# A change to a kernel

A Trainium2 kernel in raw Bass. Each change is traced through the code before it is run; then its result is given, and at the end why.

## The inputs

From the reference program:

~~~python
D_MODEL = 1024
BATCH = 1
SEQ = 256
DEPTH = 2
N_MEM = 256
D_MIX = D_MODEL
CONV_HEADS = 4
CONV_DIM = D_MIX // 4
CONV_WIDTH = 3
REC_HEADS = 4
REC_DIM = D_MIX // 2
REC_HEAD_DIM = REC_DIM // REC_HEADS
REC_EXPAND = 128
REC_FDIM = REC_HEADS * REC_EXPAND
CHUNK = 64
POOL_DIM = D_MIX - CONV_DIM - REC_DIM
POOL_WINDOWS = (2, 4, 8, 16)
POOL_GROUP = POOL_DIM // len(POOL_WINDOWS)
D_IN = 3 * CONV_DIM + 2 * REC_FDIM + 2 * REC_DIM + POOL_DIM
CA_HEADS = 4
CA_HEAD_DIM = D_MODEL // CA_HEADS
D_FF = 2816
ALPHA = (2.0 * DEPTH) ** 0.25
BETA = (8.0 * DEPTH) ** -0.25
LN_EPS = 1e-5
RMS_EPS = 1e-6
GRID_W = 64
CTX_LEN = 256
N_MIXERS = 2
N_HEADS = 8
N_KV_HEADS = 2
HEAD_DIM = D_MODEL // N_HEADS
KV_REP = N_HEADS // N_KV_HEADS
QKV_DIM = (N_HEADS + 2 * N_KV_HEADS) * HEAD_DIM
Q_BLOCK = 128
WINDOW = 128
ROPE_THETA = 10000.0
NEG_INF = -1e30
N_WINDOW_LAYERS = DEPTH // N_MIXERS
PEER_HEADS = 8
PEER_TOPK = 16
N_KEYS = 128
N_EXPERTS = N_KEYS * N_KEYS
PEER_QDIM = 256
def setup_inputs(seed=0):
    out = dict(first_inputs(seed))
    for name, value in second_inputs(seed + 1).items():
        if name != "x":
            out[name + "_2"] = value
    return out
def setup_inputs(seed=0):
    import zlib
    import numpy as np
    out = dict(_drawn_inputs(seed))
    spreads = {}
    factors = {'rec_norm_g': 8.0,
     'pool_scale': 7.025,
     'norm1_gain_2': 8.0,
     'norm2_gain_2': 4.326,
     'q_norm_gain_2': 8.0,
     'k_norm_gain_2': 8.0,
     'attn_sinks_2': 8.0}
    for name, (base, spread) in spreads.items():
        noise = np.random.default_rng([zlib.crc32(name.encode()), seed]).standard_normal(out[name].shape)
        drawn = base * np.exp(spread * noise) if base else spread * noise
        out[name] = __import__('jax').numpy.asarray(drawn.astype(out[name].dtype))
    for name, factor in factors.items():
        out[name] = (out[name] * factor).astype(out[name].dtype)
    return out
~~~

## The kernel

This version passes the check below. Parts that the changes do not touch are left out, as marked.

~~~python
from contextlib import ExitStack, contextmanager
import numpy as np
import concourse.bass as bass
from concourse import mybir
F32 = mybir.dt.float32
BF16 = mybir.dt.bfloat16
U32 = mybir.dt.uint32
U8 = mybir.dt.uint8
ALU = mybir.AluOpType
ACT = mybir.ActivationFunctionType
AX = mybir.AxisListType.X
P = 128
D = 1024
KT = D // P
T = 256
NB = T // P
L = 2
# ... lines 18 to 36 left out
WR = 4
MIX_CHUNKS = 64
ADA_CHUNKS, QKV_CHUNKS, WO_CHUNKS, PQ_CHUNKS = 48, 12, 8, 16
# ... lines 40 to 42 left out
FIRST_ADA = 12
ROW_TILES = ADA_CHUNKS - FIRST_ADA
SECOND_CHUNKS = QKV_CHUNKS + WO_CHUNKS + PQ_CHUNKS
PQ_AT = QKV_CHUNKS + WO_CHUNKS
LAYER_1 = FIRST_ADA + SECOND_CHUNKS
# ... lines 48 to 53 left out
ROW_LOADS = (FIRST_ADA - WR + QKV_CHUNKS + WO_CHUNKS + 2 * PQ_CHUNKS) // WR + CTX_MOD_ROWS + 1
# ... lines 55 to 64 left out
QUERY_PARTS = (0, 2), (2, 4), (4, 8), (8, 12), (12, 16)
QUERY_BANKS = 0, 1, 0, 1, 0
SCORE_AT = 0, 512, 0, 1024, 1536
LAST_PART = len(QUERY_PARTS) - 1
AHEAD_CHUNKS = QUERY_PARTS[LAST_PART][0]
# ... lines 70 to 94 left out
CONSTS = dict(ident=128, mean_d=128, rot=128, cos=256, sin=256, rcount=512, restart=256,
# ... lines 96 to 99 left out
    at, out = 0, {}
# ... lines 101 to 104 left out
AHEAD = dict(chunk_done=WR, gate_done=2, up_done=2, down_done=2, row_used=GR, h_done=1, z_done=1, hidden_done=1)
class Lane:
    def __init__(self, eng, refills=()):
        self.eng, self.refills, self.loops, self.count = eng, refills, [], {}
    def begin(self, name):
        return 0 if name in self.refills else AHEAD.get(name, 0)
    def now(self, sem, back=0):
        v = self.count.setdefault(sem.name, self.begin(sem.name)) - back
        for reg, per in self.loops:
            if per.get(sem.name):
                v = reg * per[sem.name] + v
        return v
    def skip(self, sem, by):
        self.count[sem.name] = self.count.get(sem.name, self.begin(sem.name)) + by
# ... lines 119 to 121 left out
    def adds(self, sem, by=1):
        self.skip(sem, by)
        return by
# ... lines 125 to 135 left out
def program(nc, a, out):
    with ExitStack() as ctx:
        def sems(names):
            return [ctx.enter_context(nc.semaphore(n)) for n in names.split()]
# ... lines 140 to 144 left out
        (silu_done, hidden_done, resid_done, resid_pairs, mean_done, centred_done, square_done, square_pairs, var_done,
         std_done, scaled_done, h_done) = sems(
            "silu_done hidden_done resid_done resid_pairs mean_done centred_done square_done square_pairs var_done "
            "std_done scaled_done h_done")
# ... lines 149 to 160 left out
        (sq2_done, ms2_done, std2_done, norm2_done, mod2_done) = sems(
            "sq2_done ms2_done std2_done norm2_done mod2_done")
# ... lines 163 to 172 left out
        (mod_row_taken, mod_tm_in, row_step, row_summed) = sems("mod_row_taken mod_tm_in row_step row_summed")
# ... lines 174 to 186 left out
        def sb(name, cols, dt=F32):
            return ctx.enter_context(nc.sbuf_tensor(name, [P, cols], dt))
# ... lines 189 to 195 left out
        x_t = view(sb("x_t", KT * T), 0, KT, T)
# ... lines 197 to 215 left out
        first = sb("first", L * n_first)
# ... lines 217 to 242 left out
        ident, mean_d, rot = const("ident"), const("mean_d"), const("rot")
        cos, sin, restart, iota = const("cos"), const("sin"), const("restart"), const("iota")
        rcount = const("rcount", 2, T)
        ALL, FIRST_BLOCK, LAST_BLOCK = slice(0, T), slice(0, P), slice(P, T)
# ... lines 247 to 274 left out
        sq2 = view(arena, 0, KT, T)
# ... lines 276 to 304 left out
        top_iu = arena[:, 12544:12800].bitcast(U32).rearrange("p (j k) -> p j k", k=TOPK)
        cand2 = view(arena, 12800, PEER_H, TOPK * TOPK)
        onehot = [arena[:, at:at + D].bitcast(BF16).rearrange("p (h k a) -> p h k a", k=TOPK, a=TOPK)
                  for at in (8192, 12800)]
        pscore2 = view(arena, 14848, 2 * PEER_H, N_KEYS)
        products = [view(arena, 16896 + D * i, D) for i in range(2)]
        ada_row = [view(arena, at, 512) for at in (16896, 18532)]
        mod_row = view(arena, 6144, 512)
        row_acc = view(arena, 6656, 512)
        mod_tm = view(mem_tile, 6 * T, P)
        mod_rows = nc.dram_tensor("mod_rows", (2, ADA_CHUNKS * P), F32, kind="Internal").ap()
        ps_a = ctx.enter_context(nc.psum_tensor("ps_a", [P, 2048], F32))
        ps_b = ctx.enter_context(nc.psum_tensor("ps_b", [P, 1024], F32))
        ps_c = ctx.enter_context(nc.psum_tensor("ps_c", [P, 512], F32))
        ps_d = ctx.enter_context(nc.psum_tensor("ps_d", [P, 512], F32))
        acc_t = view(ps_a, 0, KT, T)
        def query_place(l, i):
            return (l * N_PAIRS + 1 + i) % PAIRS
        block = ctx.enter_context(nc.Block())
        @block.sync
# ... lines 325 to 331 stand in the diff
                turns = n // WR
                per = {f"weights_{s}": 16 for s in range(WR)}
                if turns > 2:
                    with sp.loop(turns, chunk_done=WR, **per) as i:
                        for s in range(WR):
# ... lines 337 to 343 stand in the diff
                    fw[:, ft % 2, part, :],
                    a["ffn"][bass.ds(tile, 1), part, :, :].rearrange("a p c -> (a p) c")).then_inc(
                    ff_in[part][ft % 2], sp.adds(ff_in[part][ft % 2], 16))
            chunk_loads(a["second_w"], 0, WR)
            for s in range(WR):
                eng.dma_start(rows[:, GR - WR + s, :], a["second_w"][WR + s]).then_inc(early_in[s], 16)
            eng.dma_start(consts[:, :], a["consts"]).then_inc(consts_in, 16)
            eng.dma_start(ctx_t, a["ctx_t"]).then_inc(ctx_in, 16)
            chunk_loads(a["second_w"], 2 * WR, FIRST_ADA - 2 * WR)
            eng.dma_start(first[:, :], a["vecs1"]).then_inc(first_in, 16)
            eng.dma_start(subk, a["subk"]).then_inc(subk_in, 16)
            def mod_row_loads(i):
                chunk_loads(a["second_w"], LAYER_1 + WR * ROW_AT[i], WR)
            chunk_loads(a["second_w"], FIRST_ADA, QKV_CHUNKS)
            mod_row_loads(0)
            chunk_loads(a["second_w"], FIRST_ADA + QKV_CHUNKS, WO_CHUNKS)
            mod_row_loads(1)
            chunk_loads(a["second_w"], FIRST_ADA + PQ_AT, PQ_CHUNKS)
            eng.dma_start(masks_u32[:, :], a["masks"]).then_inc(x_mem_masks_in, 16)
            eng.dma_start(x_t, a["x_t"]).then_inc(x_mem_masks_in, 16)
            eng.dma_start(mem_t, a["mem_t"]).then_inc(x_mem_masks_in, 16)
            chunk_loads(a["second_w"], FIRST_ADA + PQ_AT, PQ_CHUNKS)
# ... lines 366 to 369 left out
            for l in range(L):
                mix_at, row_at = l * MIX_CHUNKS, CTX_MOD_ROWS + 4 * l
                for w in range(2):
# ... lines 373 to 376 left out
                        mod_row_loads(row_at)
                    else:
                        chunk_loads(a["mix_w"], mix_at + (MIX_CHUNKS - WR), WR)
                        mod_row_loads(row_at + 1)
                        mod_row_loads(row_at + 2)
                    with sp.loop(FT_TURNS, **ff_turn) as i:
                        for ft in range(FT_STEP):
                            for part in range(3):
                                ff_loads(i * FT_STEP + (l * (2 * FT) + (w * FT + 2 + ft)), ft, part)
                    if w == 0:
                        chunk_loads(a["mix_w"], mix_at, MIX_CHUNKS - WR)
                    else:
                        mod_row_loads(row_at + 3)
            def query_loads(l, at, i0, i1):
                for i in range(i0, i1):
                    eng.dma_start(pairs[:, query_place(l, i), :, :],
                                  a["second_w"][at + PQ_AT + 2 * i:at + PQ_AT + 2 * i + 2].rearrange(
                                      "a p c -> p a c")).then_inc(query_in[i], 16)
            mod_row_loads(MOD_ROWS - 2)
            chunk_loads(a["second_w"], FIRST_ADA, 2 * WR)
# ... lines 397 to 404 stand in the diff
                eng.wait_ge(out_done, 16 * MOD_ROWS // 2)
            eng.dma_start(mod_tm[0:2 * ADA_CHUNKS, :], mod_rows.rearrange("c (j t) -> (c j) t", t=P)).then_inc(
                mod_tm_in, 16)
            chunk_loads(a["second_w"], FIRST_ADA + QKV_CHUNKS + WR, WO_CHUNKS - WR)
            chunk_loads(a["second_w"], FIRST_ADA + PQ_AT + AHEAD_CHUNKS, PQ_CHUNKS - AHEAD_CHUNKS)
            chunk_loads(a["second_w"], FIRST_ADA + QKV_CHUNKS, WO_CHUNKS + PQ_CHUNKS)
            chunk_loads(a["second_w"], LAYER_1 + ADA_CHUNKS, 4)
            eng.wait_ge(chunk_done, sp.now(chunk_done))
            eng.dma_start(window, a["window"]).then_inc(window_in, 16)
            eng.wait_ge(pair_used, N_PAIRS)
            query_loads(1, LAYER_1 + ADA_CHUNKS, 0, 4)
            chunk_loads(a["second_w"], LAYER_1 + ADA_CHUNKS + WR, QKV_CHUNKS - WR)
            query_loads(1, LAYER_1 + ADA_CHUNKS, 4, AHEAD_CHUNKS // 2)
            chunk_loads(a["second_w"], LAYER_1 + ADA_CHUNKS + QKV_CHUNKS, WO_CHUNKS)
            chunk_loads(a["second_w"], LAYER_1 + ADA_CHUNKS + PQ_AT + AHEAD_CHUNKS, PQ_CHUNKS - AHEAD_CHUNKS)
            chunk_loads(a["second_w"], LAYER_1 + ADA_CHUNKS + QKV_CHUNKS, WO_CHUNKS + PQ_CHUNKS)
            eng.wait_ge(x_final, sp.next(x_final, KT + (L * NB - 1) * KT))
            eng.dma_start(out[:, :, FIRST_BLOCK], x_t[:, :, FIRST_BLOCK]).then_inc(stored, 16)
            for k in range(0, KT, KT // 2):
                ks = slice(k, k + KT // 2)
                eng.wait_ge(x_final, sp.next(x_final, KT // 2))
                eng.dma_start(out[:, ks, LAST_BLOCK], x_t[:, ks, LAST_BLOCK]).then_inc(stored, 16)
            eng.wait_ge(stored, 48)
        @block.gpsimd
        def _(eng):
# ... lines 430 to 433 left out
            def gather(table, where, at=0, n=SLOTS):
                per = {f"rows_{s}": 32 for s in range(GR)}
                with po.loop(n // (2 * GR), row_used=2 * GR, idx_now_done=2, **per) as i:
                    for half in range(2):
                        eng.wait_ge(row_used, po.now(row_used, -1))
                        G.tensor_copy(
                            idx_now[:, half, :], where[:, bass.ds(i * (2 * GR) + (at + half * GR), GR)]).then_inc(
                                idx_now_done, po.adds(idx_now_done))
                        eng.wait_ge(idx_now_done, po.now(idx_now_done))
                        for s in range(GR):
                            eng.wait_ge(row_used, po.next(row_used))
                            pause()
                            G.indirect_dma_start(
                                rows[:, s, :], None, table,
                                bass.IndirectOffsetOnAxis(ap=idx_now[:, half, s:s + 1], axis=0)).then_inc(
# ... lines 449 to 462 left out
            with po.loop(L, idx_done=1, **slots) as l:
                eng.wait_ge(idx_done, po.next(idx_done))
                pause()
                gather(rows_of_tables, idx[:, bass.ds(l, 1), :].rearrange("p a s -> p (a s)"))
                gather(rows_of_tables, idx_v[:, bass.ds(l, 1), :].rearrange("p a s -> p (a s)"))
# ... lines 468 to 470 left out
            for l in range(L):
                for n in range(N_PAIRS):
# ... lines 473 to 478 left out
                    if 1 <= n <= AHEAD_CHUNKS // 2:
                        eng.wait_ge(query_used, po.next(query_used, 2))
                    slot = (l * N_PAIRS + n) % PAIRS
                    G.indirect_dma_start(
                        pairs[:, slot, :, :].rearrange("p c d -> p (c d)"), None, a["peer_uv"],
                        bass.IndirectOffsetOnAxis(ap=idx[:, b, s:s + 1], axis=0)).then_inc(
                            pairs_in[slot], po.adds(pairs_in[slot], 16))
        @block.tensor
        def _(eng):
# ... lines 488 to 492 left out
            def acc_groups(src, cols=ALL, ready=None, at=0):
                for j in range(KT):
                    w = chunk((j + at) % WR)
                    for k in range(KT):
                        if ready and j == 0:
                            ready(k)
                        ins = mm(acc_t[:, j, cols], w[:, k * P:(k + 1) * P], src[:, k, cols], start=k == 0,
                                 stop=k == KT - 1)
                    ins.then_inc(chunk_done, pe.adds(chunk_done))
            def fm_group(c, bank, src, act_ready=None, between=None):
                for t in range(2):
# ... lines 504 to 506 left out
                    for k in range(KT):
                        if t == 0 and act_ready:
                            act_ready(k)
                        ins = mm(bank[:, t * T:(t + 1) * T], w[:, k * P:(k + 1) * P], src[:, k, :],
                                 start=k == 0, stop=k == KT - 1)
                    ins.then_inc(chunk_done, pe.adds(chunk_done))
            def tm_group(c, bank, src):
                w = [chunk((c + t) % WR) for t in range(2)]
                for b in range(NB):
                    for k in range(KT):
                        ins = mm(bank[:, b * T:(b + 1) * T], src[:, k, b * P:(b + 1) * P],
# ... lines 518 to 520 left out
            def mean_of(src, bank, weights, ready, n_ready):
                for k in range(KT):
                    if k % (KT // n_ready) == 0:
                        eng.wait_ge(ready, pe.next(ready))
                    ins = mm(bank, weights, src[:, k, :], start=k == 0, stop=k == KT - 1)
                return ins
# ... lines 527 to 555 left out
            def mod_row_free():
                if pe.now(mod_row_taken):
                    eng.wait_ge(mod_row_taken, pe.now(mod_row_taken))
            def rms(cols=ALL):
                mean_of(sq2[:, :, cols], ps_c[:, cols], mean_d, sq2_done, 4).then_inc(ms2_done, pe.adds(ms2_done))
            def mod_ready(k):
                eng.wait_ge(mod2_done, pe.next(mod2_done))
            def qk_stats(n, g, rope):
# ... lines 564 to 566 left out
                mm(ps_a[:, D:D + 512], mean_d, view(arena, 9216 + 512 * g, 512), start=True, stop=True).then_inc(
# ... lines 568 to 574 left out
            def last_keys_values():
                for t in range(2):
                    for k in range(KT):
                        if t == 0:
                            mod_ready(k)
                        ins = mm(ps_b[:, t * T + P:(t + 1) * T], wring[:, t, k * P:(k + 1) * P], h2[:, k, LAST_BLOCK],
                                 start=k == 0, stop=k == KT - 1)
                    ins.then_inc(chunk_done, pe.adds(chunk_done))
                for k in range(KT):
                    ins = mm(ps_b[:, 512 + T:1024], h2[:, k, LAST_BLOCK],
# ... lines 585 to 587 left out
            def qkv(rope):
# ... lines 589 to 592 left out
                else:
                    fm_group(0, ps_b[:, 0:512], h2, mod_ready)
                    mod_row_free()
# ... lines 596 to 626 left out
            def half_weights(h, probs_h, over_h):
                eng.wait_ge(s_prob, pe.next(s_prob))
                for j in range(4):
                    for r in range(2):
                        at = j % 2 * T + r * P
                        ins = mm((ps_c, ps_d)[j // 2][:, at:at + P], probs_h[:, r, j * P:(j + 1) * P],
# ... lines 633 to 644 left out
            def block_attention(l):
# ... lines 646 to 656 left out
                if l == 0:
                    mod_row_free()
# ... lines 659 to 666 left out
            def attention(blocks, windowed, units=NB * GROUPS):
# ... lines 668 to 686 left out
                for u in range(units):
# ... lines 688 to 690 left out
                    for j in blocks:
                        if u or j >= 2:
                            eng.wait_ge(pt_taken, pe.next(pt_taken))
                        for r in range(REP):
                            ins = mm((ps_c, ps_d)[j % 2][:, r * P:(r + 1) * P], probs[u % 2][:, r, j * P:(j + 1) * P],
# ... lines 696 to 708 left out
            def first_scores(l):
                rms(FIRST_BLOCK)
# ... lines 711 to 715 left out
                for i in range(LAST_PART):
# ... lines 717 to 724 left out
                    if i == 1:
                        if l == 0:
                            eng.wait_ge(mods_done, 7)
                        for k in range(KT):
                            ins = nc.tensor.transpose((ps_c, ps_d)[k // 4][:, k % 4 * P:(k % 4 + 1) * P],
# ... lines 730 to 758 left out
            def peer_scores():
                rms()
# ... lines 761 to 763 left out
                for b in range(NB):
                    for g in range(PQ_CHUNKS // WR):
                        if b == 0 and g == 1:
                            mod_row_free()
# ... lines 768 to 786 left out
            def weighted_sums(l):
                def ctx_piece(n):
                    if n == CTX_MEAN:
                        rms()
                    elif n == X_MEAN:
                        rms(FIRST_BLOCK)
# ... lines 793 to 822 left out
                    elif n == CTX_STATS:
                        eng.wait_ge(qk_sq_done, pe.next(qk_sq_done))
                        mm(ps_d[:, :], mean_d, view(arena, 9216 + 512 * 4, 512), start=True, stop=True).then_inc(
# ... lines 826 to 828 left out
                def second_block(n):
                    if n in LAST_QUERIES:
                        t = LAST_QUERIES.index(n)
                        query_product(LAST_PART, AHEAD_CHUNKS + t, chunk(t)).then_inc(chunk_done, pe.adds(chunk_done))
# ... lines 833 to 852 left out
                    if n == B1_MEAN:
                        mean_of(sq_b, ps_c[:, LAST_BLOCK], mean_d, sq2_done, 4).then_inc(ms2_done, pe.adds(ms2_done))
                    if n in PQ_SLOTS:
                        i = PQ_SLOTS.index(n)
                        if i == 0:
                            for k in range(KT):
                                eng.wait_ge(mod2_done, pe.next(mod2_done))
                            for k in range(KT):
                                ins = nc.tensor.transpose(ps_a[:, D + k * P:D + (k + 1) * P], h2[:, k, LAST_BLOCK],
# ... lines 862 to 865 left out
                        query_chunk(i // WR, i % WR, LAST_BLOCK)
# ... lines 867 to 923 left out
            rms()
# ... lines 925 to 930 left out
            mod_row_free()
# ... lines 932 to 937 left out
            def feed_forward(h_ready):
                for j in range(4):
                    mm(ps_a[:, j * 512:(j + 1) * 512], zeros[:, 0:P], zeros[:, :], start=True, stop=False,
                       skip_group_check=True)
                def gate_up(ft, first=False):
                    bank = ps_b[:, (ft % 2) * 512:(ft % 2 + 1) * 512]
                    for part in range(2):
                        eng.wait_ge(ff_in[part][ft % 2], pe.next(ff_in[part][ft % 2], 16))
                        for k in range(KT):
                            if first and part == 0:
                                h_ready(k)
                            ins = mm(bank[:, part * T:(part + 1) * T], fw[:, ft % 2, part, k * P:(k + 1) * P],
                                     x_t[:, k, :], start=k == 0, stop=k == KT - 1)
                        ins.then_inc(ff_done[part], pe.adds(ff_done[part]))
                def down(ft, last=False):
                    eng.wait_ge(hidden_done, pe.next(hidden_done))
                    eng.wait_ge(ff_in[2][ft % 2], pe.next(ff_in[2][ft % 2], 16))
                    for j in range(KT):
                        ins = mm(acc_t[:, j, :], fw[:, ft % 2, 2, j * P:(j + 1) * P], hidden[:, ft % 2, :],
                                 start=False, stop=last, skip_group_check=True)
                        if j == KT - 1:
                            ins.then_inc(down_done, pe.adds(down_done))
                        elif last and j % 2:
                            ins.then_inc(acc_done, pe.adds(acc_done))
                gate_up(0, True)
                mod_row_free()
                per = {f"{n}_in_{s}": 16 * FT_STEP // 2 for n in ("gate", "up", "down") for s in range(2)}
                with pe.loop(FT_TURNS, hidden_done=FT_STEP, gate_done=FT_STEP, up_done=FT_STEP, down_done=FT_STEP,
                             **per):
                    for q in range(FT_STEP):
                        gate_up(q + 1)
                        down(q)
                gate_up(FT - 1)
                down(FT - 2)
                pe.skip(chunk_done, WR)
                for arrived in weights_in:
                    pe.skip(arrived, 16)
                eng.wait_ge(chunk_done, pe.now(chunk_done))
                mm(ps_d[0:2, :], mean_d[:, 0:2], row_acc, start=True, stop=True).then_inc(
                    row_summed, pe.adds(row_summed))
                pe.skip(mod_row_taken, 1)
                down(FT - 1, True)
            def mean_of_pairs(bank, ready):
                for j in range(4):
                    eng.wait_ge(ready, pe.next(ready))
                    ins = mm(bank, mean_d, sq[:, 2 * j, :], start=j == 0, stop=j == 3)
                return ins
            def layer_norm(between):
                between(0, 4)
                mean_of_pairs(ps_c[:, 0:T], resid_pairs).then_inc(mean_done, pe.adds(mean_done))
                between(4, 8 if between == mod_row_between else 11)
                if between != mod_row_between:
                    mod_row_free()
                mean_of_pairs(ps_d[:, 0:T], square_pairs).then_inc(var_done, pe.adds(var_done))
                between(8 if between == mod_row_between else 11, 16)
            def mod_row_between(i0, i1):
                if i0 == 0:
                    mod_row_free()
# ... lines 996 to 1001 left out
                    ins = mm(ps_b[:, b * T:(b + 1) * T], mem_t[:, k, b * P:(b + 1) * P],
                             wring[:, k // 4, (k % 4) * T:(k % 4 + 1) * T], start=k == 0, stop=k == KT - 1)
                    if b == NB - 1 and k % 4 == 3:
                        ins.then_inc(chunk_done, pe.adds(chunk_done))
                if i1 == 2 * KT:
                    pe.skip(z_done, 1)
            def key_between(i0, i1):
                for i in range(i0, i1):
                    t, k = i // KT, i % KT
                    if k == 0:
                        chunk(2 + t)
                    ins = mm(ps_b[:, 512 + t * T:512 + (t + 1) * T], wring[:, 2 + t, k * P:(k + 1) * P], mem_t[:, k, :],
                             start=k == 0, stop=k == KT - 1)
                    if k == KT - 1:
                        ins.then_inc(chunk_done, pe.adds(chunk_done))
                if i1 == 2 * KT:
                    pe.skip(z_done, 1)
            def h_take(k):
                eng.wait_ge(h_done, pe.next(h_done))
            def h_have(k):
# ... lines 1022 to 1028 stand in the diff
                    odd = (g + 1 if g < 12 else g) % 2
                    bank = ps_b[:, odd * 512:(odd + 1) * 512]
                    if tm:
                        tm_group(c, bank, src)
                    else:
                        fm_group(c, bank, src, ready)
                    pe.skip(z_done, 1)
                def level(i):
                    eng.wait_ge(qk_done, pe.next(qk_done))
                    if i >= 2:
                        eng.wait_ge(level_taken, pe.next(level_taken))
                    q, k = (z_q, z_f) if i == 0 else qk[i % 2]
                    for b in range(NB if i < 8 else 1):
                        for h in range(REC_H):
                            ks = slice(b * P, (b + 1) * P)
                            qs = ks if i < 8 else slice(P, 2 * P)
                            ins = mm(ps_a[:, (i % 2) * 1024 + b * 512 + h * P:(i % 2) * 1024 + b * 512 + (h + 1) * P],
                                     k[:, h, ks], q[:, h, qs], start=True, stop=True)
                    ins.then_inc(level_done, pe.adds(level_done))
                for g in range(4):
                    group(g, 2 * g + 2, x_t, h_take if g == 0 else None)
                for g in range(4, 12):
                    group(g, 2 * g + 2, x_t, tm=g < 6)
# ... lines 1052 to 1065 left out
                for j in range(2):
                    eng.wait_ge(o_square_done, pe.next(o_square_done))
                    ins = mm(ps_a[:, j * 512:(j + 1) * 512], mean_d, view(arena, 8704 + 512 * j, 512),
# ... lines 1069 to 1083 left out
                for g in range(20, 24):
                    group(g, 2 * g, x_t, h_take if g == 20 else None)
# ... lines 1086 to 1094 left out
                ca_scores(1)
                for b in range(NB):
                    eng.wait_ge(cprob_done, pe.next(cprob_done))
                    for m in range(NB):
                        for h in range(CA_H):
                            ins = nc.tensor.transpose((ps_c, ps_d)[m][:, h * P:(h + 1) * P],
                                                      ca_e[b][:, h, m * P:(m + 1) * P], ident)
                        ins.then_inc(cpt_done, pe.adds(cpt_done))
                    eng.wait_ge(cpt_taken, pe.next(cpt_taken, 2))
                    if b:
                        eng.wait_ge(co_taken, pe.next(co_taken))
                    for h in range(CA_H):
                        for c in range(2):
                            for m in range(NB):
                                v = ca_v[:, h, m, :] if h else ca_v0[:, m, :]
                                ins = mm(ps_b[:, (2 * h + c) * P:(2 * h + c + 1) * P], v[:, c * P:(c + 1) * P],
                                         ca_pt[:, m, h, :], start=m == 0, stop=m == 1)
                    ins.then_inc(co_done, pe.adds(co_done))
                eng.wait_ge(co_taken, pe.next(co_taken))
                acc_groups(ca_o)
# ... lines 1115 to 1125 stand in the diff
                first_scores(l)
                weighted_sums(l)
                if l == 0:
                    eng.wait_ge(roped, pe.next(roped))
        @block.scalar
        def _(eng):
            ac = Lane(eng)
            def act(out, in_, func, **k):
                return nc.scalar.activation(out, in_, func, **k)
            def squares(src, ready=None, cols=ALL):
                for j in range(4):
                    if ready is not None:
                        eng.wait_ge(ready, ac.next(ready, 2))
                    act(
                        sq2[:, 2 * j:2 * j + 2, cols], src[:, 2 * j:2 * j + 2, cols], ACT.Square).then_inc(
                            sq2_done, ac.adds(sq2_done))
            def deviation(cols=ALL):
                eng.wait_ge(ms2_done, ac.next(ms2_done))
                act(std[:, cols], ps_c[:, cols], ACT.Sqrt, bias=eps[:, 1:2]).then_inc(std2_done, ac.adds(std2_done))
            def modulate(l, part, who, cols=ALL):
                for k in range(KT):
                    if k % 2 == 0:
                        eng.wait_ge(norm2_done, ac.next(norm2_done))
                    act(h2[:, k, cols], h2[:, k, cols], ACT.Identity, scale=gains[:, l, part, k, who:who + 1],
                                            bias=mods[:, l, 24 * part + k, who:who + 1]).then_inc(
                                                mod2_done, ac.adds(mod2_done))
            def rms(src, l, part, who, ready=None, cols=ALL):
                squares(src, ready, cols)
                deviation(cols)
                modulate(l, part, who, cols)
# ... lines 1156 to 1210 left out
            def half_weights(pt_h):
                for i in range(2):
                    eng.wait_ge(pt_done, ac.next(pt_done))
                    act(pt_h[:, 2 * i:2 * i + 2, :], (ps_c, ps_d)[i][:, :].rearrange("p (j t) -> p j t", t=T),
# ... lines 1215 to 1234 left out
            def attention(blocks, sink, units=NB * GROUPS):
# ... lines 1236 to 1245 left out
                for u in range(units):
# ... lines 1247 to 1249 left out
                    for j in blocks:
                        eng.wait_ge(pt_done, ac.next(pt_done))
                        act(pt[:, j, :], (ps_c, ps_d)[j % 2][:, :], ACT.Copy).then_inc(pt_taken, ac.adds(pt_taken))
# ... lines 1253 to 1261 left out
            def first_scores(l):
                ac.skip(chunk_done, WO_CHUNKS)
                rms(x_t, l, 1, 0, x_added, FIRST_BLOCK)
# ... lines 1265 to 1268 left out
                act(h_tm[:, 0, 0:512], ps_c[:, :], ACT.Copy)
# ... lines 1270 to 1293 left out
            def peer_scores(src, l, who):
                ac.skip(chunk_done, WO_CHUNKS)
                rms(src, l, 1, who, x_added)
# ... lines 1297 to 1315 left out
            def weighted_sums(l):
                def second_block(n):
# ... lines 1318 to 1324 left out
                    if n == B1_ADD:
                        ac.skip(chunk_done, WO_CHUNKS)
                        for j in range(4):
                            eng.wait_ge(x_added, ac.next(x_added, 2))
                            act(sq_b[:, 2 * j:2 * j + 2, :], x_t[:, 2 * j:2 * j + 2, LAST_BLOCK], ACT.Square).then_inc(
                                sq2_done, ac.adds(sq2_done))
                    if n == B1_STD:
                        deviation(LAST_BLOCK)
                    if n == B1_NORM:
                        modulate(l, 1, 0, LAST_BLOCK)
# ... lines 1335 to 1376 left out
                def ctx_piece(n):
# ... lines 1378 to 1380 left out
                    elif n == CTX_STD:
                        deviation()
                    elif n == CTX_MOD:
                        modulate(1, 0, 1)
# ... lines 1385 to 1387 left out
                    elif n == X_RMS:
                        eng.wait_ge(x_final, ac.now(x_final, -KT))
                        squares(x_t, cols=FIRST_BLOCK)
                    elif n == X_STD:
                        deviation(FIRST_BLOCK)
                    elif n == X_MOD:
                        modulate(1, 0, 0, FIRST_BLOCK)
# ... lines 1395 to 1414 left out
            eng.sem_inc(h_done, AHEAD["h_done"])
# ... lines 1416 to 1426 left out
            deviation()
            ada_row_take(2)
            eng.wait_ge(gains_done, ac.next(gains_done))
            modulate(0, 0, 1)
# ... lines 1431 to 1434 left out
            def feed_forward():
                def tile(ft):
                    eng.wait_ge(up_done, ac.next(up_done))
                    act(
                        silu[:, ft % 2, :], ps_b[:, (ft % 2) * 512:(ft % 2) * 512 + T], ACT.Silu).then_inc(
                            silu_done, ac.adds(silu_done))
                tile(0)
                with ac.loop(FT_TURNS, up_done=FT_STEP, silu_done=FT_STEP, hidden_done=FT_STEP):
                    for q in range(FT_STEP):
                        eng.wait_ge(hidden_done, ac.now(hidden_done))
                        tile(q + 1)
                        ac.skip(hidden_done, 1)
                eng.wait_ge(hidden_done, ac.now(hidden_done))
                tile(FT - 1)
                ac.skip(hidden_done, 2)
            def layer_norm(n):
# ... lines 1451 to 1458 left out
                for k in range(KT):
                    if k % 2 == 0:
                        eng.wait_ge(scaled_done, ac.next(scaled_done))
                    act(x_t[:, k, :], r[:, k, :], ACT.Identity, scale=vec(cur, fc, "ln_g", n * KT + k),
                                         bias=vec(cur, fc, "ln_b", n * KT + k)).then_inc(h_done, ac.adds(h_done))
            for l in range(L):
                row_at = CTX_MOD_ROWS + 4 * l
                eng.wait_ge(layer_vecs, ac.next(layer_vecs))
                feed_forward()
# ... lines 1468 to 1526 left out
                        ins = act(ca_e[b][:, h, :], ps_a[:, b * 1024 + h * T:b * 1024 + (h + 1) * T], ACT.Exp,
                                  scale=CA_SCALE, bias=stats[:, 24 + 4 * b + h:25 + 4 * b + h],
                                  accum_out=stats[:, 32 + 4 * b + h:33 + 4 * b + h])
                    ins.then_inc(cexp_done, ac.adds(cexp_done))
                for b in range(NB):
                    if b:
                        eng.wait_ge(co_done, ac.now(co_done))
                    for m in range(NB):
                        eng.wait_ge(cpt_done, ac.next(cpt_done))
                        act(ca_pt[:, m, :, :], (ps_c, ps_d)[m][:, :], ACT.Copy).then_inc(cpt_taken, ac.adds(cpt_taken))
                    eng.wait_ge(co_done, ac.next(co_done))
                    for j in range(2):
                        ins = act(ca_o[:, 4 * j:4 * j + 4, b * P:(b + 1) * P],
                                  ps_b[:, j * 512:(j + 1) * 512].rearrange("p (k t) -> p k t", t=P), ACT.Copy)
                    ins.then_inc(co_taken, ac.adds(co_taken))
                ac.skip(chunk_done, KT)
                layer_norm(2)
                mod_row_take(row_at + 1, 1, mod_row)
                feed_forward()
                mod_row_take(row_at + 2, 2, mod_row)
                layer_norm(3)
# ... lines 1548 to 1555 stand in the diff
                else:
                    ac.skip(x_final, KT)
                    rms(x_t, l, 0, 0, x_final, LAST_BLOCK)
                qkv(l, 2, True)
                block_attention(l)
                first_scores(l)
                weighted_sums(l)
        @block.vector
        def _(eng):
            ve = Lane(eng, ("down_done",))
            V = nc.vector
            def bcast(ap, *shape):
                return ap.to_broadcast([P, *shape])
            def modulation(l, j0, j1, product):
                at = sc_["ada_b"][0] + ADA_CHUNKS * l
                V.tensor_tensor(mods[:, l, j0:j1], product,
                                bcast(second[:, at + j0:at + j1].unsqueeze(2), j1 - j0, 2),
                                ALU.add).then_inc(mods_done, ve.adds(mods_done))
            def gain(l, part):
                eng.wait_ge(mods_done, ve.now(mods_done))
# ... lines 1576 to 1594 left out
            def rms(src, cols=ALL):
                n = cols.stop - cols.start
                eng.wait_ge(std2_done, ve.next(std2_done))
                V.reciprocal(std[:, cols], std[:, cols]).then_inc(dve_step, ve.adds(dve_step))
                eng.wait_ge(dve_step, ve.now(dve_step))
                for j in range(4):
                    V.tensor_tensor(h2[:, 2 * j:2 * j + 2, cols], src[:, 2 * j:2 * j + 2, cols],
                                                         bcast(std[:, cols].unsqueeze(1), 2, n), ALU.mult).then_inc(
                                                             norm2_done, ve.adds(norm2_done))
# ... lines 1604 to 1690 left out
            def gated_add(x, ps, l, part, who, added, ready=None, tiles=0, cols=ALL):
# ... lines 1692 to 1697 left out
            def best_step(step, values, left, top, at):
                if step == 2:
                    return V.match_replace(left, top[:, 0:8], values, LOWEST)
                src, best = (values, slice(0, 8)) if step < 2 else (left, slice(8, 16))
                if step in (0, 3):
                    return V.max(top[:, best], src)
                return V.max_index(at[:, best], top[:, best], src)
# ... lines 1705 to 1791 left out
            def sum_slot(s, w, acc, first=False):
                eng.wait_ge(rows_in[s], ve.next(rows_in[s], 16))
                if first:
# ... lines 1795 to 1805 left out
            def turn_begin(summing, i, at):
                eng.wait_ge(dve_step, ve.now(dve_step))
                if summing:
                    eng.wait_ge(row_used, ve.now(row_used))
                    V.tensor_copy(stage[:, :], wts[:, bass.ds(i * TURN_SLOTS + at, TURN_SLOTS)]).then_inc(
# ... lines 1811 to 1818 left out
            def turn_end(summing, i, at):
                if not summing:
                    eng.wait_ge(row_used, ve.now(row_used))
                    V.tensor_copy(dots[:, bass.ds(i * TURN_SLOTS + at, TURN_SLOTS)], stage[:, :]).then_inc(
# ... lines 1823 to 1836 left out
            def gated_add_block(l, b):
                for k in range(KT):
# ... lines 1839 to 1843 left out
                    tokens = x_t[:, k, b * P:(b + 1) * P]
# ... lines 1845 to 1847 left out
            def weighted_sums(l):
# ... lines 1849 to 1857 left out
                def second_block(n):
# ... lines 1859 to 1862 left out
                    if n == B1_ADD:
                        eng.wait_ge(chunk_done, ve.next(chunk_done, WO_CHUNKS))
                        for k in range(KT):
                            V.scalar_tensor_tensor(x_t[:, k, LAST_BLOCK], ps_a[:, D + k * P:D + (k + 1) * P],
                                                   mods[:, l, 16 + k, 0:1], x_t[:, k, LAST_BLOCK], ALU.mult,
                                                   ALU.add).then_inc(x_added, ve.adds(x_added))
                    if n == B1_NORM:
                        rms(x_t, LAST_BLOCK)
                        ve.skip(chunk_done, PQ_CHUNKS)
                def slots(n0, n1):
                    for n in range(n0, n1):
# ... lines 1874 to 1877 left out
                        if l == 0 and n == X_NORM:
                            rms(x_t, FIRST_BLOCK)
                        if l == 0 and n == CTX_NORM:
                            rms(ctx_t)
# ... lines 1882 to 1914 left out
            def lower_bounds():
# ... lines 1916 to 1918 left out
                raw = [vec(first, fc, "lb", l * n_first, 4) for l in range(L)]
# ... lines 1920 to 1939 left out
                for l in range(L):
                    V.tensor_scalar(
                        vec(first, fc, "omlb", l * n_first, 4), raw[l], -1.0, 1.0, ALU.mult, ALU.add).then_inc(
# ... lines 1943 to 1955 left out
            ve.skip(chunk_done, FIRST_ADA - WR)
            rms(ctx_t)
            eng.wait_ge(ada_done, ve.next(ada_done, FIRST_ADA // WR))
            modulation(0, 0, FIRST_ADA, ps_d[:, 0:2 * FIRST_ADA].rearrange("p (j w) -> p j w", w=2))
            modulation(0, FIRST_ADA, 16, ada_cols[:, 0:URGENT_TILES, :])
            gain(0, 0)
            ada_tiles(EARLY_TILES)
            ve.skip(chunk_done, QKV_CHUNKS)
# ... lines 1964 to 1967 left out
            def project_out(x, l, who, tiles=0, cols=ALL):
                gated_add(x, acc_t, l, 0, who, x_added, chunk_done, tiles, cols)
            modulation(0, 16, 24, ada_cols[:, 16 - FIRST_ADA:24 - FIRST_ADA, :])
# ... lines 1971 to 1973 left out
            modulation(0, 24, 40, ada_cols[:, 24 - FIRST_ADA:40 - FIRST_ADA, :])
            gain(0, 1)
            eng.wait_ge(x_added, ve.now(x_added))
            rms(ctx_t)
            lower_bounds()
            ada_tiles(G2_TILES)
            modulation(0, 40, 48, ada_cols[:, 40 - FIRST_ADA:, :])
# ... lines 1981 to 2048 left out
            def feed_forward(l, w, h, summing):
                at = SLOTS - FF_SLOTS if summing else 0
                hidden_tile(0)
                some_slots(summing, h, at, HEAD_SLOTS, acc_first)
                with ve.loop(FT_TURNS, up_done=FT_STEP, silu_done=FT_STEP, down_done=FT_STEP, hidden_done=FT_STEP,
                             **per_turn) as i:
                    turn_begin(summing, i, at + HEAD_SLOTS)
                    for q in range(FT_STEP):
                        hidden_tile(q + 1)
                        turn_slots(summing, h, q * FT_SLOTS, FT_SLOTS, acc_first)
                    turn_end(summing, i, at + HEAD_SLOTS)
                mod_row_sums(l, w)
                hidden_tile(FT - 1)
                if summing:
                    phase_end(summing, h, acc_first)
            def layer_norm(fed=True, r=resid):
# ... lines 2065 to 2068 left out
                for j in range(4):
# ... lines 2070 to 2075 left out
                    V.scalar_tensor_tensor(
                        r[:, 2 * j:2 * j + 2, :], x_t[:, 2 * j:2 * j + 2, :], ALPHA, acc_t[:, 2 * j:2 * j + 2, :],
# ... lines 2078 to 2083 left out
                for j in range(4):
                    V.tensor_tensor(
                        r[:, 2 * j:2 * j + 2, :], r[:, 2 * j:2 * j + 2, :],
                        bcast(ps_c[:, 0:T].unsqueeze(1), 2, T), ALU.subtract).then_inc(
# ... lines 2088 to 2100 left out
            for l in range(L):
                eng.wait_ge(h_done, ve.now(h_done))
                V.tensor_copy(
                    cur[:, :], first[:, bass.ds(l * n_first, n_first)]).then_inc(layer_vecs, ve.adds(layer_vecs))
# ... lines 2105 to 2108 left out
                else:
                    feed_forward(l, 0, h_ctx, False)
# ... lines 2111 to 2215 left out
                src, n = pool_u, 1
                for g, dst in enumerate((pool_s[0], pool_s[1], pool_s[0], pool_s[1])):
                    t, half = g // 2, slice(64 * (g % 2), 64 * (g % 2) + 64)
                    V.tensor_tensor(dst[:, :, 2 * n - 1:], src[:, :, 2 * n - 1:], src[:, :, n - 1:T + 16 - n],
# ... lines 2220 to 2223 left out
                    src, n = dst, 2 * n
# ... lines 2225 to 2249 left out
                ve.skip(chunk_done, 2 + KT)
                for b in range(NB):
                    eng.wait_ge(cs_done, ve.next(cs_done))
                    mx, neg = stats[:, 48 + 4 * b:52 + 4 * b], stats[:, 24 + 4 * b:28 + 4 * b]
                    V.tensor_reduce(
                        mx, view(ps_a, b * 1024, CA_H, T), AX, ALU.max).then_inc(dve_step, ve.adds(dve_step))
                    eng.wait_ge(dve_step, ve.now(dve_step))
                    V.tensor_scalar(neg, mx, -CA_SCALE, None, ALU.mult).then_inc(cmax_done, ve.adds(cmax_done))
                for b in range(NB):
                    eng.wait_ge(cexp_done, ve.next(cexp_done))
                    rs = stats[:, 32 + 4 * b:36 + 4 * b]
                    V.reciprocal(stats[:, 48 + 4 * b:52 + 4 * b], rs).then_inc(dve_step, ve.adds(dve_step))
                    eng.wait_ge(dve_step, ve.now(dve_step))
                    V.tensor_tensor(
                        ca_e[b], ca_e[b], bcast(stats[:, 48 + 4 * b:52 + 4 * b].unsqueeze(2), CA_H, T),
                        ALU.mult).then_inc(cprob_done, ve.adds(cprob_done))
                some_slots(True, h_ctx, sum(MIX_SUMS[:2]), MIX_SUMS[2], acc_first)
                layer_norm(False)
                ve.skip(chunk_done, WR)
                feed_forward(l, 1, h_ctx, True)
# ... lines 2270 to 2276 stand in the diff
                    ve.skip(chunk_done, 2 * WR)
                ve.skip(chunk_done, QKV_CHUNKS)
                for g in (4, 0, 1):
                    qk_norm(g, True, T)
                half_max(l, 0, HALF_AT[0])
                qk_norm(2, True, T, 0, lambda: half_over(l, 0, over_c[0]))
                half_max(l, 1, HALF_AT[1])
                qk_norm(3, True, T, 0, lambda: half_over(l, 1, over_c[1]))
                half_max(l, 2, HALF_AT[2])
                half_max(l, 3, HALF_AT[3])
                half_over(l, 2, over_c[0])
                half_over(l, 3, over_c[1])
                project_out(x_t, l, 0, 0, FIRST_BLOCK)
                eng.wait_ge(x_added, ve.now(x_added))
                rms(x_t, FIRST_BLOCK)
                if l == 0:
                    eng.wait_ge(po_tm_done, ve.next(po_tm_done))
                    gated_add(ctx_t, acc_t, 0, 1, 1, x_final)
                    eng.wait_ge(ada_done, ve.next(ada_done))
                    by_who = ps_d[:, 0:2 * ADA_CHUNKS].rearrange("p (w j) -> p j w", w=2)
# ... lines 2297 to 2299 left out
                ve.skip(chunk_done, PQ_CHUNKS - AHEAD_CHUNKS)
                weighted_sums(l)
                eng.wait_ge(x_final, ve.now(x_final))
def shape_constants():
    t = np.arange(T)
    c = {"ident": np.eye(P), "mean_d": np.full((P, P), 1.0 / D)}
# ... lines 2306 to 2330 left out
def laid_out(x):
# ... lines 2332 to 2344 left out
    for l in range(L):
# ... lines 2346 to 2353 left out
        if l == 0:
            secw.append(ada_chunks(x["ada_w_2"][0][:, :FIRST_ADA * P]))
# ... lines 2356 to 2374 left out
    return dict(consts=consts, masks=masks, window=window, vecs1=np.concatenate(vecs1, 1),
                vecs2=np.concatenate([parts[n].reshape(P, -1) for n in SECOND], 1),
                x_t=act(x["x"][0]), mem_t=act(x["mem"][0]), ctx_t=act(x["ctx_2"][0]), ffn=np.concatenate(ffn),
                mix_w=np.concatenate(mixw), second_w=np.concatenate(secw),
                ada_rows=row_chunks(x["ada_w_2"][0][:, FIRST_ADA * P:]),
# ... lines 2380 to 2396 left out
~~~

## The check

Each version is built for the chip and then run in the instruction-level simulator with its race detector on. The run must end, and the outputs must be finite and agree with the reference within bounds. A version can fail by a data race, a semaphore race, a deadlock, NaN or inf, wrong values, a read of memory that it has not written, or a refusal by the build. The simulator fills memory that was never written with NaN and refuses most reads of bytes that still belong to an earlier tile.

## Change 1, to the kernel above

~~~diff
--- before.py
+++ after.py
@@ -325,7 +325,7 @@
         def _(eng):
             sp = Lane(eng, ("chunk_done", "gate_done", "up_done", "down_done"))
             eng.dma_start(second[:, :], a["vecs2"]).then_inc(vecs_in, 16)
-            def chunk_loads(src, at, n):
+            def chunk_loads(src, at, n, first=0):
                 def load(s, row):
                     eng.wait_ge(chunk_done, sp.next(chunk_done))
                     eng.dma_start(wring[:, s, :], row).then_inc(weights_in[s], sp.adds(weights_in[s], 16))
@@ -337,7 +337,7 @@
                             load(s, src[bass.ds(i * WR + (at + s), 1), :, :].rearrange("a p c -> (a p) c"))
                 else:
                     for j in range(n):
-                        load(j % WR, src[bass.ds(at + j, 1), :, :].rearrange("a p c -> (a p) c"))
+                        load((first + j) % WR, src[bass.ds(at + j, 1), :, :].rearrange("a p c -> (a p) c"))
             def ff_loads(tile, ft, part):
                 eng.wait_ge(ff_done[part], sp.next(ff_done[part]))
                 eng.dma_start(
@@ -397,8 +397,10 @@
             for done in ff_done:
                 eng.wait_ge(done, AHEAD[done.name] + L * 2 * FT)
             eng.wait_ge(row_used, GR + 4 * SLOTS)
-            query_loads(0, FIRST_ADA, 0, AHEAD_CHUNKS // 2)
-            chunk_loads(a["second_w"], FIRST_ADA + 2 * WR, QKV_CHUNKS - 2 * WR)
+            for i in range(0, AHEAD_CHUNKS // 2, 2):
+                query_loads(0, FIRST_ADA, i, i + 2)
+                if i < QKV_CHUNKS - 2 * WR:
+                    chunk_loads(a["second_w"], FIRST_ADA + 2 * WR + i, 2, i)
             mod_row_loads(MOD_ROWS - 1)
             chunk_loads(a["second_w"], FIRST_ADA + QKV_CHUNKS, WR)
             for out_done in mod_row_out:
@@ -1022,7 +1024,7 @@
                 if k == 0:
                     eng.wait_ge(h_done, pe.now(h_done))
             for l in range(L):
-                feed_forward(h_have)
+                feed_forward(h_take if l else h_have)
                 layer_norm(value_between)
                 def group(g, c, src, ready=None, tm=False):
                     eng.wait_ge(z_done, pe.now(z_done, 1))
@@ -1115,11 +1117,13 @@
                 layer_norm(mod_row_between)
                 feed_forward(h_take)
                 layer_norm(mod_row_between)
-                pe.skip(h_done, KT)
+            pe.skip(h_done, KT)
             for l in range(L):
-                rms(LAST_BLOCK if l else ALL)
                 if l == 0:
+                    mean_of(sq2, ps_c[:, 0:T], mean_d, sq2_done, KT).then_inc(ms2_done, pe.adds(ms2_done))
                     mod_row_part(1, 0, WR)
+                else:
+                    rms(LAST_BLOCK)
                 qkv(1 + l)
                 block_attention(l)
                 acc_groups(o_t, FIRST_BLOCK, heads_ready)
@@ -1548,8 +1552,8 @@
                 mod_row_take(row_at + 3, 1, mod_row)
             for l in range(L):
                 if l == 0:
-                    eng.wait_ge(h_done, ac.now(h_done))
-                    rms(x_t, 0, 0, 0)
+                    deviation()
+                    modulate(0, 0, 0)
                     mod_row_take(MOD_ROWS - 2, 1, ada_row[0])
                     eng.wait_ge(mod_row_out[1], ac.now(mod_row_out[1]))
                     ac.skip(x_final, KT)
@@ -2270,7 +2274,10 @@
                 layer_norm()
                 ve.skip(chunk_done, WR)
                 ve.skip(h_done, 4 * KT)
-            eng.wait_ge(h_done, ve.now(h_done))
+            for k in range(KT):
+                eng.wait_ge(h_done, ve.now(h_done, KT - 1 - k))
+                V.tensor_tensor(sq2[:, k, :], x_t[:, k, :], x_t[:, k, :], ALU.mult).then_inc(
+                    sq2_done, ve.adds(sq2_done))
             for l in range(L):
                 rms(x_t, LAST_BLOCK if l else ALL)
                 if l == 0:
~~~

### Trace

1. Hunks in order.
- `chunk_loads` gains `first=0`, and the unrolled branch picks slot `(first + j) % WR` of `wring` and `weights_in`.
- The layer-0 query loads into `pairs` are interleaved with the last four QKV chunk loads.
- PE: layer 1's opening `feed_forward` takes `h_done` tile by tile, and `pe.skip(h_done, KT)` moves behind the layer loop.
- PE: the mean before `qkv(1)` takes eight `sq2_done` steps into `ps_c[:, 0:T]`, and `mod_row_part(1, 0, WR)` follows.
- ACT: the wait on `h_done` and `rms(x_t, 0, 0, 0)` become `deviation()` and `modulate(0, 0, 0)`.
- DVE: one wait on all of `h_done` becomes eight waits, each followed by a square of `x_t[:, k, :]` into `sq2` with an increment of `sq2_done`.

2. Loads. `AHEAD_CHUNKS` is 12, so `i` is 0, 2, 4. `QKV_CHUNKS - 2 * WR` is 4.
- Trip 0: queries 0 and 1, then chunks 8 and 9 with `first` 0, in slots 0 and 1.
- Trip 2: queries 2 and 3, then chunks 10 and 11 with `first` 2, in slots 2 and 3.
- Trip 4: queries 4 and 5, no chunks.

With n = 2, `turns = n // WR` is 0, so the unrolled branch runs and every other caller keeps `first` 0. The same four rows land in the same slots, in the same `chunk_done` order.

Could a query now sit behind a chunk wait that PE cannot meet? Chunk 11 needs chunk 7 consumed, which happens inside `qkv(1)`. Queries are consumed later, in `first_scores(l)`. `query_loads` has no wait of its own, and `eng.wait_ge(row_used, GR + 4 * SLOTS)` still precedes all of them. No cycle arises.

3. `h_done` on PE. The count begins at 1. Layer 0 takes 8 at `group(g, ...)` for g = 0, 8 at g = 20 and 8 in the second `feed_forward(h_take)`, giving 25. The fourth norm's eight were formerly skipped. Now layer 1's `h_take` waits for 26 to 33. Layer 1 adds 24 for 57, and the moved skip gives 65. Totals agree with ACT's 1 + 2 * 32.

Is anything exposed by starting layer 1's gate products early? Product k reads `x_t[:, k, :]` after that tile's increment. The zeroing of `ps_a` was already ahead of `h_have`, and DVE's reads of `acc_t` are covered by the four `resid_pairs` waits in `mean_of_pairs`. `cur` is read by ACT in the printed lines, and DVE still waits for the whole `h_done` before rewriting it. `gate_up(0, True)` fills `ps_b[:, 0:512]`, and `mod_row_free()` follows before the other half. This is the order the inner `feed_forward(h_take)` has too.

4. DVE squares. After two skips of 32 the count is 65, so `ve.now(h_done, KT - 1 - k)` waits for 58 at k = 0, 61 at k = 3 and 65 at k = 7. Value 58 is the first tile of the last norm. Each operand is an fp32 SBUF tile on all partitions, legal for a VectorE `tensor_tensor`.

Does `sq2[:, k, :]` overwrite something ACT still reads? ACT reads `r[:, k, :]` for later tiles meanwhile. The place of `resid` is left out. If it coincides with `sq2` at offset 0, tile k has already been read; another offset cannot be judged here.

5. `sq2_done` now has increments from DVE and ACT. Could a wait be met by the wrong engine? ACT's earlier squares were all taken by PE before the feed-forward phases. ACT's next squares, in `first_scores`, wait on `x_added`, which follows PE's products after the eight waits. PE waits eight times, since `KT // n_ready` is 1, and DVE adds eight. `ms2_done` then reaches `deviation()`, `std2_done` reaches DVE's reciprocal, and four `norm2_done` reach `modulate`. This chain is sound.

6. What did the removed ACT `rms` also order? ACT's stream ended the layer with `layer_norm(3)`, then `mod_row_take(row_at + 3, 1, mod_row)`, then the wait and the squares. PE's old mean waited for those squares, so PE could not pass it before the take had read its PSUM row; the PSUM page calls ScalarE's queue strict FIFO.

Now the squares come from DVE, which waits only on `h_done`. The last `h_done` increment is issued before `mod_row_take(row_at + 3, ...)`. So PE's eight waits say nothing about that take.

7. Does PE then touch the bank the take reads? The mean writes `ps_c`. Next comes `mod_row_part(1, 0, WR)`, whose row ACT takes by `mod_row_take(MOD_ROWS - 2, 1, ada_row[0])`, with the same second argument 1 as the take of `row_at + 3`. The bodies of `mod_row_part` and `mod_row_take` are left out.

The call sites place the bank. `fm_group(0, ps_b[:, 0:512], ...)` and `gate_up(0, True)` run before `mod_row_free()`, so the row is not in the first half of `ps_b`. `ps_a` is `acc_t`, and `ps_c` and `ps_d` hold the norm statistics. The second half of `ps_b` remains.

8. Could another wait order them? `mod_row_free()` waits on `mod_row_taken`; the printed callers state it themselves, `mod_row_between` at `i0 == 0` included. None stands between the final `layer_norm(mod_row_between)` and `mod_row_part(1, 0, WR)`; the next is in `qkv`, after `fm_group(0, ...)`. The weights for the part come from `mod_row_loads(MOD_ROWS - 2)`, gated by PE's own `chunk_done`. Neither yields an edge from ACT's take.

So PE may start a new row in the bank while ACT reads the old one. The PSUM page says a TensorE write and a ScalarE read on one bank and quadrant at once collide and are not arbitrated; the same bytes are also overwritten.

9. Weighing. Loads, `h_done` counts and the `sq2_done` chain close. The `resid` overlap stays open on unseen lines. The strongest fault is the lost order between the take of `row_at + 3` and `mod_row_part(1, 0, WR)`: a PSUM write against an unfinished read that nothing printed orders, which a race detector should report whatever the timing. A free hidden inside `mod_row_part` would save it, but the explicit frees at call sites speak against one. The forecast is a data race on that PSUM bank.

Verdict before the run: it fails with a data race (chance of passing: 17 in 100).

### Result

The version failed with a data race.

~~~text
PsumBankConflict: PSUM bank conflict (core 0): PE WRITE(ps_b) and the earlier Activation READ(ps_b) both use PSUM bank 5, partitions 0-31, and nothing orders them: the earlier instruction is Activation instruction #419 and engine PE is only synchronized with Activation instructions through #418.
Prior Instruction I-12675 : ACT Activation wait:S[mod_row_out_0]>=80 out=[dt.float32@arena_set+6144:[[19044, 2], [1, 512]]] in=[dt.float32@ps_b_set+512:[[1024, 2], [1, 512]], 0, 1, 0] func=ActivationFunctionType.Copy  update:S[mod_row_taken]++1
Current Instruction I-6993 :  PE Matmult wait:S[weights_0]>=928 out=[dt.float32@ps_b_set+512:[[1024, 2], [1, 512]]] in=[dt.float32@wring_set:[[4096, 128], [1, 512]], dt.float32@cond_set:[[16, 128], [1, 2]]] start_tensor_calc=True stop_tensor_calc=False tile_size=(128, 32) tile_position=(0, 0) 
~~~

## Trying a fix

Steps 6 to 8 found this fault. The PE Matmult into ps_b, bank 5, opens mod_row_part(1, 0, WR); Activation #419, the Copy to arena offset 6144, is the take of row_at + 3. PE knows Activation only through #418, so mod_row_free() must precede the part.

~~~diff
--- before.py
+++ after.py
@@ -1122,4 +1122,5 @@
                 if l == 0:
                     mean_of(sq2, ps_c[:, 0:T], mean_d, sq2_done, KT).then_inc(ms2_done, pe.adds(ms2_done))
+                    mod_row_free()
                     mod_row_part(1, 0, WR)
                 else:
~~~

mod_row_free() waits for the mod_row_taken count that the Copy raises, so the part starts after that read. ACT issues the take before deviation(), and it needs nothing from the new part, so no cycle appears. The risk is that the left-out code advances PE's count only later, or that a second race, such as one on h2 or sq2, was hidden. The first is unlikely, since mod_row_between relies on the same count. Chance of passing: 87 in 100.

The patched version passed the check.

The run bears out the cause: with `mod_row_free()` ahead of the part the conflict is gone, and neither risk that the forecast named showed; the patched version was not run on a chip. The line that advances PE's count of `mod_row_taken` for this take is left out, so that the wait covers this Copy rests on the run and not on the printed code. The patch cures the fault with a real wait. It gives up only the overlap of the part with the take; the mean still runs ahead. The call could also stand before the mean, holding that too. No run tested the load hunks alone.

## Why change 1 failed

The rule is the PSUM page's: two engines on one bank and quadrant need an ordering. Before the change, ACT's own order gave it: the take came ahead of the squares in one FIFO queue, so PE's wait on `sq2_done` covered both.

That page says a TensorE write colliding with a ScalarE read is not arbitrated, raises an error and mostly returns wrong data. A chip that overlaps them would be harmed; how often was not run.

The trace in hindsight. The forecast was right, by the real cause. Steps 6 to 8 decided it: the lost ACT order, the second half of `ps_b`, and no free between the last norm and the part.

Recounted, these hold: `h_done` on PE 1 + 24 = 25, then 57, then 65; DVE waits 58 to 65; slots 0 to 3 for the four chunks.

Step 7 placed the bank by inference, the bodies of `mod_row_part` and `mod_row_take` being left out; the message confirms it. Step 9's doubt about a free hidden inside `mod_row_part` is settled: the message finds no ordering. Step 4's doubt about `resid` and `sq2` rested on left-out lines; the patched version keeps those squares and raised no fault, which settles it for the checker only.

To carry over. When work that a consumer waits on moves to another engine, list every earlier instruction of the old engine that the wait also covered. For each access among them, in SBUF or PSUM, that conflicts with later work of the consumer, check that some ordering remains, or add one.
